# A change to a kernel

A Trainium2 kernel in Tile. Each change is traced through the code before it is run; then its result is given, and at the end why.

## The inputs

From the reference program:

~~~python
D_MODEL = 1024
BATCH = 1
SEQ = 128
DEPTH = 2
DEC_BATCH = 1
DEC_SEQ = 256
PAST_LEN = 128
GRID_W = 64
HEAD_DIM = 64
D_MIX = D_MODEL
GROUP_W = D_MIX // 4
H_A = GROUP_W // HEAD_DIM
H_B = GROUP_W // HEAD_DIM
KV_B = H_B // 2
H_C = GROUP_W // HEAD_DIM
KV_C = H_C // 2
D_HY = GROUP_W
HY_ORDER = 2
HY_IN = (HY_ORDER + 1) * D_HY
SHORT_CONV = 3
FILTER_EMB = 33
FILTER_FW = 64
HY_FAST_DECAY = 0.3
HY_SLOW_DECAY = 1.5
HY_TARGET = 0.01
D_FF = 256 * ((8 * D_MODEL // 3 + 255) // 256)
N_MOD = 9
MLSTM_CHUNK = 64
Q_BLOCK = 128
WINDOW = 128
ROPE_BASE = 10000.0
EPS = 1e-6
IN_SIZES = (GROUP_W, GROUP_W, GROUP_W, GROUP_W, 2 * H_A, 2 * H_A,
            GROUP_W, KV_B * HEAD_DIM, KV_B * HEAD_DIM,
            GROUP_W, KV_C * HEAD_DIM, KV_C * HEAD_DIM,
            HY_IN)
N_IN = sum(IN_SIZES)
F32 = jnp.float32
kernel_name = 'hybrid_diffusion_trunk_step'
_first_inputs = setup_inputs
_narrow_inputs = setup_inputs
~~~

The reference program's inputs, by name, type and shape:

~~~text
x_prompt: float32 [1, 128, 1024]
x_sample: float32 [1, 256, 1024]
state_mlstm_C: float32 [1, 2, 2, 4, 64, 64]
state_mlstm_n: float32 [1, 2, 2, 4, 64]
state_mlstm_m: float32 [1, 2, 2, 4]
cache_gattn_k: float32 [1, 2, 128, 2, 64]
cache_gattn_v: float32 [1, 2, 128, 2, 64]
cache_swa_k: float32 [1, 2, 128, 2, 64]
cache_swa_v: float32 [1, 2, 128, 2, 64]
c: float32 [1, 1024]
c_ctx: float32 [1024]
w_ada: float32 [2, 1024, 9216]
b_ada: float32 [2, 9216]
g_ff1: float32 [2, 1024]
w1_gate: float32 [2, 1024, 2816]
w1_up: float32 [2, 1024, 2816]
w1_down: float32 [2, 2816, 1024]
g_mix: float32 [2, 1024]
w_in: float32 [2, 1024, 2832]
b_gates: float32 [2, 16]
g_mlstm: float32 [2, 256]
g_qnorm: float32 [2, 64]
g_knorm: float32 [2, 64]
sinks: float32 [2, 4]
conv_w: float32 [2, 3, 768]
conv_b: float32 [2, 768]
filt_w1: float32 [2, 33, 64]
filt_b1: float32 [2, 64]
filt_w2: float32 [2, 64, 64]
filt_b2: float32 [2, 64]
filt_w3: float32 [2, 64, 256]
filt_b3: float32 [2, 256]
filt_freq: float32 [2, 64]
hyena_bias: float32 [2, 256]
w_out: float32 [2, 1024, 1024]
g_ff2: float32 [2, 1024]
w2_gate: float32 [2, 1024, 2816]
w2_up: float32 [2, 1024, 2816]
w2_down: float32 [2, 2816, 1024]
g_final: float32 [1024]
~~~

## The kernel

This version passes the check below. Parts that the changes do not touch are left out, as marked.

~~~python
import math
from contextlib import ExitStack
import numpy as np
import concourse.bass as bass
import concourse.tile as tile
from concourse import mybir
from concourse._compat import with_exitstack
F32 = mybir.dt.float32
F32R = mybir.dt.float32r
BF16 = mybir.dt.bfloat16
I32 = mybir.dt.int32
AF = mybir.ActivationFunctionType
ALU = mybir.AluOpType
AX = mybir.AxisListType
P = 128
DM = 1024
KD = DM // P
NP_, NS = 128, 256
NT = NP_ + NS
DEPTH = 2
# ... lines 21 to 23 left out
HD = 64
EPS = 1e-6
NEG = -1.0e30
CW = 256
KC = 4
# ... lines 29 to 33 left out
def make_constants():
# ... lines 35 to 60 left out
    half = 16
# ... lines 62 to 64 left out
    for part, pos in ((0, tok // 64), (1, tok % 64)):
# ... lines 66 to 83 left out
def trunk_kernel(ctx: ExitStack, tc: tile.TileContext, I: dict, C: dict, O: list):
    nc = tc.nc
    V, S, G, T = nc.vector, nc.scalar, nc.gpsimd, nc.tensor
    const = ctx.enter_context(tc.tile_pool(name="const", bufs=1))
# ... lines 88 to 92 left out
    sm = ctx.enter_context(tc.tile_pool(name="sm", bufs=2))
# ... lines 94 to 98 left out
    def small(name):
        return psm.tile([P, 512], F32, tag="sm", name=name)
# ... lines 101 to 112 left out
    def columns(name, loads):
        vrow = sm.tile([P, P], F32, tag="vrow", bufs=2, name="vrow" + name)
        r0 = 0
        for nm_, ap, n, eng in loads:
            eng.dma_start(out=vrow[r0:r0 + n, :], in_=ap)
            rows[nm_] = (name, r0)
            r0 += n
        def finish(pin=lambda ins: ins):
            t = const.tile([P, r0], F32, name="cols" + name)
            pv = small("pv" + name)
            pin(T.transpose(pv[:, :r0], vrow[:r0, :], ident[:r0, :r0]))
            pin(S.copy(t, pv[:, :r0]))
            ctile[name] = t
        return finish
# ... lines 127 to 129 left out
    def row128(ap):
        return ap.rearrange("l (k p) -> (l k) p", p=P)
    cols_c = columns("c", [("c", row128(I["c"]), 8, nc.sync), ("c_ctx", I["c_ctx"].rearrange("(k p) -> k p", p=P), 8, nc.scalar)])
    xst = flat(2, 3 * DM).rearrange("p (b d) -> p b d", b=3)
    for b in range(3):
        nc.sync.dma_start(out=xst[:, b, :], in_=I["x_prompt"][0] if b == 0 else I["x_sample"][0, (b - 1) * P:b * P, :])
    ident = cload("ident", [P, P], C["ident"], eng=nc.scalar)
    cols_b0 = columns("b0", [("b_ada0", row128(I["b_ada"][0:1]), 72, nc.scalar), ("g_ff1", row128(I["g_ff1"]), 16, nc.scalar)])
    ones = const.tile([P, P], F32, name="ones")
    V.memset(ones, 1.0)
    sc = const.tile([P, KD, 2], F32, name="sc")
# ... lines 141 to 144 left out
    G.memset(bmul, 1.0)
    def ada_bias(l):
        S.copy(badd[:, l, :], col(f"b_ada{l}", 0, 72))
        for i in range(3):
            p0 = (3 * i + 1) * KD
            S.activation(out=badd[:, l, p0:p0 + KD], in_=badd[:, l, p0:p0 + KD], func=AF.Identity, bias=1.0)
    def ada_gain(g, i):
        p0 = (3 * i + 1) * KD
        S.copy(bmul[:, :, p0:p0 + KD], col(g, 0, 16).rearrange("p (l k) -> p l k", l=DEPTH))
        if i != 1:
            G.memset(bmul[:, :, p0 + KD:p0 + 2 * KD], 0.5)
    def residual_in(acc, sqs):
        cols_c()
        S.activation(out=sc[:, :, 0], in_=col("c_ctx", 0, 8), func=AF.Silu)
        S.activation(out=sc[:, :, 1], in_=col("c", 0, 8), func=AF.Silu)
        for b in range(3):
            tb = slice(b * P, (b + 1) * P)
            sq = sqs[:, b, :].rearrange("p (k t) -> p k t", k=KD)
            for q in range(2):
                px = small(f"px{b}_{q}")
                for k in range(4):
                    T.transpose(px[:, k * P:(k + 1) * P], xst[:, b, (q * 4 + k) * P:(q * 4 + k + 1) * P], ident)
# ... lines 167 to 169 left out
            V.tensor_reduce(out=acc[:, tb], in_=sq.rearrange("p k t -> p t k"), axis=AX.X, op=ALU.add)
# ... lines 171 to 173 left out
    def rsqrt(a, shape, tag):
        y = sm.tile(shape, F32, tag=tag + "y", name=tag + "y")
        t = sm.tile(shape, F32, tag=tag + "t", name=tag + "t")
        ai, yi = a.bitcast(I32), y.bitcast(I32)
        V.tensor_scalar(out=yi, in0=ai, scalar1=1, scalar2=None, op0=ALU.logical_shift_right)
        V.tensor_scalar(out=yi, in0=yi, scalar1=-1.0, scalar2=float(0x5F3759DF), op0=ALU.mult, op1=ALU.add)
        for _ in range(3):
            V.tensor_tensor(out=t, in0=a, in1=y, op=ALU.mult)
            V.scalar_tensor_tensor(out=t, in0=t, scalar=-0.5, in1=y, op0=ALU.mult, op1=ALU.mult)
            V.scalar_tensor_tensor(out=y, in0=t, scalar=1.5, in1=y, op0=ALU.add, op1=ALU.mult)
# ... lines 184 to 192 left out
    def weights_split(st, nk, ncol, name):
# ... lines 194 to 196 left out
        split_ins[:] = [S.copy(hi[:, :n], st[:, :n]),
                        V.tensor_tensor(out=lo[:, :n], in0=st[:, :n], in1=hi[:, :n].bitcast(F32), op=ALU.subtract)]
        return (hi[:, :n].rearrange("p (k f) -> p k f", k=nk), lo[:, :n].rearrange("p (k f) -> p k f", k=nk))
    def prod3(out, lh, ll, rh, rl, start, stop):
        T.matmul(out, lhsT=lh, rhs=rh, start=start, stop=False)
        T.matmul(out, lhsT=lh, rhs=rl, start=False, stop=False)
        T.matmul(out, lhsT=ll, rhs=rh, start=False, stop=stop)
    def split(src, hi, lo):
        S.copy(hi, src)
        V.tensor_tensor(out=lo, in0=src, in1=hi.bitcast(F32), op=ALU.subtract)
    mod = const.tile([P, DEPTH, 72, 2], F32, name="mod")
    junk = const.tile([P, P], F32, name="junk")
    def mcol(l, part, s, k):
        return mod[:, l, part * KD + k, s:s + 1]
    def ada_load(w, l, kt, n):
        nc.sync.dma_start(out=w, in_=I["w_ada"][l][:, kt * P:(kt + n) * P].rearrange("(k p) f -> p k f", p=P))
    def ada_finish(l, kt, n, sums):
# ... lines 214 to 235 stand in the diff
        ada_load(w, l, kt, n)
        yield True
        acc = ada_acc()
        for k in range(KD):
# ... lines 240 to 246 stand in the diff
            turn[0] ^= 1
            return flat(2 * pair + turn[0], KD * n * P).rearrange("p (k f) -> p k f", k=KD)
        return stage
# ... lines 250 to 255 stand in the diff
            if self.units:
                g = ada_steps(*self.units.pop(0), self.stage)
                next(g)
                self.run.append(g)
        def __call__(self, steps):
            self.credit += steps
            while self.credit >= 1.0 and (self.run or self.units):
# ... lines 263 to 270 stand in the diff
                    self.start()
        def drain(self):
            while self.run or self.units:
                self(1.0)
    class Norm:
        def __init__(self, name, l=0, sh=0, scl=0, early=True, pair=0):
            self.name, self.l, self.sh, self.scl, self.early, self.pair = name, l, sh, scl, early, pair
            self.acc = sm.tile([P, NT], F32, tag="sqacc", bufs=1, name="acc" + name)
        def prep(self, k):
            if k == 0 and self.early:
                self.alloc_x()
            if k == 0:
                S.activation(out=self.acc, in_=x[k], func=AF.Square)
            else:
                sq = sm.tile([P, NT], F32, tag="nt", bufs=3, name="sq")
                S.activation(out=sq, in_=x[k], func=AF.Square)
                V.tensor_tensor(out=self.acc, in0=self.acc, in1=sq, op=ALU.add)
            if self.early:
                self.gained(k)
        def alloc_x(self):
            self.xh, self.xl = wide(2 * self.pair), wide(2 * self.pair + 1)
        def gained(self, k):
            t = sm.tile([P, NT], F32, tag="nt", bufs=3, name="nt")
            for s, (t0, n) in enumerate(STREAMS):
                S.activation(out=t[:, t0:t0 + n], in_=x[k][:, t0:t0 + n], func=AF.Identity, scale=mcol(self.l, self.scl, s, k))
            split(t, self.xh[:, k, :NT], self.xl[:, k, :NT])
        def rstd(self):
            return self.rms_root(self.rms_sum())
        def rms_sum(self):
            st = small("st" + self.name)
            for b in range(3):
                tb = slice(b * P, (b + 1) * P)
                T.matmul(st[:, b:b + 1], lhsT=self.acc[:, tb], rhs=ones[:, 0:1], start=True, stop=True)
            return st
        def rms_root(self, st):
            ms = sm.tile([P, 3], F32, tag="ms", name="ms")
            V.tensor_scalar(out=ms, in0=st[:, 0:3], scalar1=1.0 / DM, scalar2=EPS, op0=ALU.mult, op1=ALU.add)
            return rsqrt(ms, [P, 3], "nr")
        def shift_cols(self):
            b = mod[:, self.l, self.sh * KD:(self.sh + 1) * KD, :]
            split(b, self.xh[:, :, NT:XC], self.xl[:, :, NT:XC])
        def rbcast(self, r=None):
            r = r or self.rstd()
            dg = sm.tile([P, 3, P], F32, tag="dg", bufs=1, name="dg")
            V.tensor_tensor(out=dg, in0=bc(ident.unsqueeze(1), [P, 3, P]), in1=bc(r.unsqueeze(2), [P, 3, P]), op=ALU.mult)
            rb = small("rb" + self.name)
            T.matmul(rb[:, :NT], lhsT=ones, rhs=dg.rearrange("p b t -> p (b t)"), start=True, stop=True)
            self.r = sm.tile([P, NT], F32, tag="rbs", bufs=1, name="rbs")
            S.copy(self.r, rb[:, :NT])
# ... lines 320 to 327 left out
        def apply_k(self, k):
            t = sm.tile([P, NT], F32, tag="nt", bufs=3, name="nt")
            for s, (t0, n) in enumerate(STREAMS):
                tb, shift = slice(t0, t0 + n), mcol(self.l, self.sh, s, k)
                if k % 2:
                    if s == 0:
                        V.tensor_tensor(out=t, in0=x[k], in1=self.r, op=ALU.mult)
                    S.activation(out=t[:, tb], in_=t[:, tb], func=AF.Identity, scale=mcol(self.l, self.scl, s, k), bias=shift)
# ... lines 336 to 339 left out
                S.activation(out=self.hh[k][:, tb], in_=t[:, tb], func=AF.Identity, bias=shift)
                V.scalar_tensor_tensor(out=self.hl[k][:, tb], in0=t[:, tb], scalar=shift, in1=self.hh[k][:, tb].bitcast(F32), op0=ALU.add, op1=ALU.subtract)
    def resid(k, ps, l, part):
        for s, (t0, n) in enumerate(STREAMS):
            V.scalar_tensor_tensor(out=x[k][:, t0:t0 + n], in0=ps[:, t0:t0 + n], scalar=mcol(l, part, s, k),
                                   in1=x[k][:, t0:t0 + n], op0=ALU.mult, op1=ALU.add)
    SPLIT = 12
    def ffn(l, wg, wu, wd, gate, name, nm, nxt, units, mid=None, last=None, pre=None):
        with ExitStack() as pools:
            ht = pools.enter_context(tc.tile_pool(name="ht" + name, bufs=2, reuse_waits="tile"))
            ah, al = [], []
            def hid_tiles(i, f0, f1):
                hid = pools.enter_context(tc.tile_pool(name=f"hid{i}{name}", bufs=1, reuse_waits="tile"))
                for f in range(f0, f1):
                    for q, ts in (("h", ah), ("l", al)):
                        ts.append(hid.tile([P, NT], F32R, name=f"a{q}{f}"))
            hid_tiles(0, 0, SPLIT)
            up = Filler(units[0], stager(nm.pair))
            dn = Filler(units[1], stager(1 - nm.pair))
            ru = 8.0 * len(units[0]) / (4 * (KF // 2 - 2)) * 1.03
            rd = 8.0 * len(units[1]) / 24 * 1.03
# ... lines 361 to 363 left out
            def gate_up(j, kc):
                if (j, kc) not in ahead:
                    ahead[j, kc] = {q: weights(w_ap[l][kc * P:(kc + KC) * P, j * CW:(j + 1) * CW], KC, CW, f"{q}{name}{j}_{kc}")
                                    for q, w_ap in (("g", wg), ("u", wu))}
                return ahead[j, kc]
            joined = {}
            def join(p, m):
                sg, su, bt = ht.tile([P, NT], F32, tag="sg", name="sg"), ht.tile([P, NT], F32, tag="su", name="su"), ht.tile([P, 2, 2], F32, tag="bt", name="bt")
                for i, (q, t) in enumerate((("g", sg), ("u", su))):
                    if pre:
                        bt = pre["shift"][:, :, m, :]
                    else:
                        S.copy(bt[:, i, :], p[q][m][:, NT:XC])
# ... lines 377 to 471 left out
    def hyena_filters(fp):
# ... lines 473 to 504 left out
        yield
        cols_f(tc.keep_in_program_order)
        fr = col("filt_freq")
        def coarse(t, shape, magic, name):
            c = fp.tile(shape, F32, name=name + "c")
            f = fp.tile(shape, F32, name=name + "f")
            tc.keep_in_program_order(V.tensor_scalar(out=c, in0=t, scalar1=magic, scalar2=None, op0=ALU.add))
            V.tensor_scalar(out=c, in0=c, scalar1=magic, scalar2=None, op0=ALU.subtract)
            V.tensor_tensor(out=f, in0=t, in1=c, op=ALU.subtract)
# ... lines 514 to 516 left out
        pA, pB = small("fpsA"), small("fpsB")
        for l in range(DEPTH):
            r = slice(l * 64, (l + 1) * 64)
# ... lines 520 to 523 left out
        S.copy(sA, pA[:, :NT])
        S.copy(sB, pB[:, :NT])
        V.tensor_tensor(out=s1, in0=sA, in1=sB, op=ALU.add)
# ... lines 527 to 529 left out
        V.tensor_scalar(out=arg, in0=a1, scalar1=frc, scalar2=None, op0=ALU.mult)
# ... lines 531 to 537 left out
        yield
        ps2 = small("fps2")
        for l in range(DEPTH):
            r = slice(l * 64, (l + 1) * 64)
            T.matmul(ps2[r, :NT], lhsT=fw2[r, :], rhs=z1[r, :], start=True, stop=True)
        arg2, s2 = ftile("farg"), ftile("fs")
        V.tensor_scalar(out=s2, in0=ps2[:, :NT], scalar1=col("filt_b2"), scalar2=None, op0=ALU.add)
        V.tensor_scalar(out=arg2, in0=s2, scalar1=fr, scalar2=None, op0=ALU.mult)
# ... lines 546 to 549 left out
        yield
        for l in range(DEPTH):
            r = slice(l * 64, (l + 1) * 64)
            hb = fp.tile([P, 3, 256], F32, tag="hb", name=f"hb{l}")
            for b in range(3):
                p3 = small(f"fps3_{l}_{b}")
                T.matmul(p3[:, :256], lhsT=z2[r, b * P:(b + 1) * P], rhs=fw3[r, :], start=True, stop=True)
                V.tensor_tensor(out=hb[:, b, :], in0=p3[:, :256], in1=fb3[:, l, :], op=ALU.add)
            V.tensor_tensor(out=hb, in0=hb, in1=win, op=ALU.mult)
            for si, L, blks, nft in HPARTS:
                for f0, fn in nft:
                    yield
                    ph = small(f"ph{l}_{si}_{f0}")
                    forward_dft(ph, dftf, L, f0, fn, hb, blks, 256)
                    H = fp.tile([P, 512], F32, tag="Hst", bufs=1, name=f"H{l}_{si}_{f0}")
                    S.copy(H[:fn], ph[:fn, :])
                    hd = dram.tile([fn, 512], F32, name=f"Hd{l}_{si}_{f0}")
                    nc.gpsimd.dma_start(out=hd, in_=H[:fn])
                    Hd[l, si, f0] = hd
    def mixer_constants():
        K = {}
        wmask32 = sm.tile([P, 2 * P], F32, tag="nt", bufs=3, name="wmask32")
        nc.gpsimd.dma_start(out=wmask32, in_=C["wmask"])
        K["wmask"] = const.tile([P, 2 * P], BF16, name="wmask")
        tc.keep_in_program_order(S.copy(K["wmask"], wmask32))
        K["ident16"] = const.tile([P, P], BF16, name="ident16")
        tc.keep_in_program_order(S.copy(K["ident16"], ident))
        for nm_, ap, shape in (("gq", I["g_qnorm"], [P, DEPTH, HD]), ("gk", I["g_knorm"], [P, DEPTH, HD]),
                               ("sinks", I["sinks"], [P, DEPTH, 4])):
            K[nm_] = const.tile(shape, F32, name=nm_)
            nc.gpsimd.dma_start(out=K[nm_], in_=ap.partition_broadcast(P))
        tc.keep_in_program_order(V.tensor_scalar(out=K["gq"], in0=K["gq"], scalar1=0.125, scalar2=None, op0=ALU.mult))
        K["nsinks"] = const.tile([P, DEPTH, 4], F32, name="nsinks")
        tc.keep_in_program_order(V.tensor_scalar(out=K["nsinks"], in0=K["sinks"], scalar1=-1.0, scalar2=None, op0=ALU.mult))
        for nm_ in ("bi", "bf", "m0r"):
            K[nm_] = const.tile([GR, DEPTH], F32, name=nm_)
            G.memset(K[nm_], 0.0)
            for d in range(2):
                src = I["state_mlstm_m"][0][:, d, :] if nm_ == "m0r" else I["b_gates"][:, 4 * d + (8 if nm_ == "bf" else 0):][:, 0:4]
                nc.gpsimd.dma_start(out=K[nm_][d * GB:d * GB + 4, :], in_=src.rearrange("l h -> h l"), allow_slow_non_contiguous=True)
        return K
    GB = 32
    GR = GB + 4
    def mixer(l, K, nm, nxt, fill):
        win_l = I["w_in"][l]
        mxs = ExitStack()
        mx = mxs.enter_context(tc.tile_pool(name=f"mx{l}", bufs=1, reuse_waits="tile"))
        am = mxs.enter_context(tc.tile_pool(name=f"at{l}", bufs=1, reuse_waits="tile"))
        mes = ExitStack()
        ml = mes.enter_context(tc.tile_pool(name=f"ml{l}", bufs=1, reuse_waits="tile"))
        nm.shift_cols()
        gsml = ml.tile([P, 256], F32, name="gsml")
        nc.gpsimd.dma_start(out=gsml, in_=I["g_mlstm"][l:l + 1].partition_broadcast(P).rearrange("p o d -> p (o d)"))
        cmask = cload(f"cmask{l}", [P, 512], C["cmask"], mx)
        rope = cload(f"rope{l}", [P, 2, 2, HD], C["rope"].rearrange("(b p) a d -> p b a d", p=P), mx)
        def tok_major(ps, c0, name):
# ... lines 606 to 611 stand in the diff
                        kk = kc + k
                        T.matmul(ps[b], lhsT=hh[kk][:, tb], rhs=w[0][:, k, :], start=(kk == 0), stop=False)
                        T.matmul(ps[b], lhsT=hl[kk][:, tb], rhs=w[0][:, k, :], start=False, stop=False)
                        T.matmul(ps[b], lhsT=hh[kk][:, tb], rhs=w[1][:, k, :], start=False, stop=(kk == KD - 1))
        def head_rstd(src, nh, tag):
            ms = sm.tile([P, 3, nh], F32, tag=tag + "ms", bufs=1, name=tag + "ms")
            for b in range(3):
                sq = am.tile([P, 384], F32, tag="rt", bufs=2, name="hsq")
                S.activation(out=sq[:, :nh * HD], in_=src(b), func=AF.Square)
                V.tensor_reduce(out=ms[:, b, :], in_=sq[:, :nh * HD].rearrange("p (h d) -> p h d", h=nh), axis=AX.X, op=ALU.add)
            V.tensor_scalar(out=ms, in0=ms, scalar1=1.0 / HD, scalar2=EPS, op0=ALU.mult, op1=ALU.add)
            return rsqrt(ms, [P, 3, nh], tag)
        def to_cat(src, k0):
            for m in range(2):
                p = small("pcat")
                for b in range(3):
                    T.transpose(p[:, b * P:(b + 1) * P], src[:, b, m * P:(m + 1) * P], ident)
# ... lines 629 to 631 left out
        for i, c0 in enumerate((C_AQ, C_AK)):
            p = [mm(f"pqk{m}") for m in range(2)]
            for kc in range(0, KD, KC):
                w = weights(win_l[kc * P:(kc + KC) * P, c0:c0 + CW], KC, CW, f"aqk{l}{i}{kc}")
                if i == 0 and kc:
                    rr = nm.rstd()
                for k in range(KC) if kc and i == 0 else (None,):
                    for m in range(2):
                        for k_ in (range(KC) if k is None else (k,)):
                            kk = kc + k_
                            prod3(p[m][:, :XC], w[0][:, k_, m * P:(m + 1) * P], w[1][:, k_, m * P:(m + 1) * P], nm.xh[:, kk, :], nm.xl[:, kk, :], kk == 0, kk == KD - 1)
                if i == 0 and kc:
# ... lines 644 to 648 left out
        def qk_scaled():
            for i in range(4):
# ... lines 651 to 654 left out
                for s, (t0, n) in enumerate(STREAMS):
                    S.activation(out=qk[:, i, t0:t0 + n], in_=qk[:, i, t0:t0 + n], func=AF.Identity, bias=bt[:, s:s + 1], scale=c)
# ... lines 657 to 659 left out
        G.memset(gpad, 0.0)
        G.tensor_copy(out=gpad.rearrange("p (k g f) -> p k g f", k=KD, g=4)[:, :, :, 0:4], in_=gw.rearrange("p k (g f) -> p k g f", g=4))
        gwh, gwl = weights_split(gpad, KD, P, f"gates{l}")
        pg = small("gates")
# ... lines 664 to 666 left out
        def grow(tag):
            return ml.tile([GR, NT], F32, tag=tag, bufs=1 if tag == "ga" else 2, name="g" + tag)
        fg, la, Br, ar, Mr = (grow(t) for t in ("E", "E", "nb", "ga", "nb"))
        S.copy(fg, pg[64:64 + GR, :NT])
        V.tensor_scalar(out=fg, in0=fg, scalar1=K["bf"][:, l:l + 1], scalar2=None, op0=ALU.add)
        V.scalar_tensor_tensor(out=la, in0=fg, scalar=-1.0, in1=fg, op0=ALU.mult, op1=ALU.min)
        S.activation(out=la, in_=la, func=AF.Exp)
        S.activation(out=la, in_=la, func=AF.Ln, bias=1.0)
        V.scalar_tensor_tensor(out=fg, in0=fg, scalar=0.0, in1=la, op0=ALU.min, op1=ALU.subtract)
        def scan(o, i, inits, **ops):
            for r in (slice(0, GB), slice(GB, GR)):
                for (t0, n), init in zip(STREAMS, inits):
                    f = lambda t: t[r, t0:t0 + n] if r.start == 0 else t[r, t0:t0 + n][:, ::-1]
                    one = lambda: bc(ones[r, 0:1], [r.stop - r.start, n])
                    V.tensor_tensor_scan(out=f(o), data0=f(i) if o is Mr else one(), data1=f(i), initial=init if isinstance(init, float) else init[r], **ops)
        scan(Br, fg, (0.0, 0.0), op0=ALU.mult, op1=ALU.add)
        V.scalar_tensor_tensor(out=ar, in0=pg[0:GR, :NT], scalar=K["bi"][:, l:l + 1], in1=Br, op0=ALU.add, op1=ALU.subtract)
        scan(Mr, ar, (0.0, K["m0r"][:, l:l + 1]), op0=ALU.max, op1=ALU.max)
        mrd = dram.tile([8, NT], F32, name=f"mrd{l}")
        for d in range(2):
            nc.gpsimd.dma_start(out=mrd[d * 4:d * 4 + 4, :], in_=Mr[d * GB:d * GB + 4, :])
        mt, wr = grow("E"), grow("E")
# ... lines 689 to 695 stand in the diff
        for i, t in enumerate((ar, em, wr)):
            for b in range(3):
                T.transpose(pr[:, (3 * i + b) * GR:(3 * i + b + 1) * GR], t[:, b * P:(b + 1) * P], ident[:GR, :GR])
        gt = mx.tile([P, 3, 3, 8], F32, name="gt")
        prv = pr[:, 0:9 * GR].rearrange("p (i b g) -> p i b g", i=3, b=3)
        for d in range(2):
            for i in range(3):
                S.copy(gt[:, i, :, d * 4:d * 4 + 4], prv[:, i, :, d * GB:d * GB + 4])
        at, emt, wi = gt[:, 0], gt[:, 1], gt[:, 2, 1:3]
        pvo = [mm(f"pvo{b}") for b in range(3)]
        tok_major(pvo, C_AV, f"avo{l}")
        va = ml.tile([P, 3, 4, HD + 1], F32, name="va")
        so = ml.tile([P, 3, 256], F32, name="so")
        G.memset(va[:, :, :, HD:HD + 1], 1.0)
        for b in range(3):
            S.copy(va[:, b, :, 0:HD], pvo[b][:, 0:256].rearrange("p (h d) -> p h d", h=4))
        for b in range(3):
            S.activation(out=so[:, b, :], in_=pvo[b][:, 256:512], func=AF.Sigmoid)
        V.tensor_tensor(out=so, in0=so, in1=bc(gsml.unsqueeze(1), [P, 3, 256]), op=ALU.mult)
        Cn = ml.tile([P, 2, 2, HD + 1], F32, name="Cn")
        for d in range(2):
            for par in range(2):
                nc.gpsimd.dma_start(out=Cn[par * 64:par * 64 + 64, d, :, 0:HD],
                                    in_=I["state_mlstm_C"][0, l, d].rearrange("(hh par) d e -> par d hh e", par=2)[par])
                nc.gpsimd.dma_start(out=Cn[par * 64:par * 64 + 64, d, :, HD:HD + 1],
                                    in_=I["state_mlstm_n"][0, l, d].rearrange("(hh par) (d o) -> par d hh o", par=2, o=1)[par],
                                    allow_slow_non_contiguous=True)
        scP = ml.tile([P, 4, P], F32, name="scP")
        for par in range(2):
            pP = small("pP")
            r = slice(par * 64, par * 64 + 64)
            for c in range(2):
                T.matmul(pP[:, c * P:(c + 1) * P], lhsT=qk[r, 2 + c, 0:NP_], rhs=qk[r, c, 0:NP_], start=True, stop=True)
            S.copy(scP[:, par::2, :], pP[:, 0:256].rearrange("p (h t) -> p h t", h=2))
        kS = ml.tile([P, 4, HD], F32, name="kS")
        pk = small("pk")
        for m in range(2):
            T.transpose(pk[:, m * P:(m + 1) * P], qk[:, 2 + m, 0:NP_], ident)
        S.copy(kS, pk[:, 0:256].rearrange("p (h d) -> p h d", h=4))
        kw = ml.tile([P, 2, 4, HD], F32, name="kw")
        hs = ml.tile([P, 3, 256], F32, name="hs")
        for h in range(4):
            r, c = slice((h % 2) * 64, (h % 2) * 64 + 64), h // 2
            pS = small("pS")
# ... lines 740 to 743 left out
            for d in range(2):
                g = d * 4 + h
                nb = ml.tile([P, NT], F32, tag="nb", bufs=2, name="nb")
                nc.gpsimd.dma_start(out=nb, in_=mrd[g].partition_broadcast(P))
                E = ml.tile([P, 512], F32, tag="E", bufs=2, name="E")
                a = lambda b: at[:, b, g:g + 1]
                tsw = nb[:, NP_:NT].rearrange("p (b t) -> p b t", b=2)[:, ::-1, :]
                md = cmask[:, 128:256] if d == 0 else cmask[:, 256:384]
                def diff(o, i, bias, mask):
                    V.scalar_tensor_tensor(out=o, in0=i, scalar=bias, in1=mask, op0=ALU.subtract, op1=ALU.add)
                two = lambda ap: ap.rearrange("p (b t) -> p b t", b=2)
                diff(E[:, 0:128], nb[:, 0:NP_], a(0), md)
                if d == 0:
                    diff(two(E[:, 128:384]), tsw, a(1), two(cmask[:, 0:256]))
                    diff(E[:, 384:512], nb[:, 256:384], a(2), md)
                else:
                    diff(E[:, 128:256], nb[:, 128:256], a(1), md)
# ... lines 761 to 765 left out
                po = small("poq")
# ... lines 767 to 773 left out
                G.memset(num[:, 0, :], 0.0)
                V.tensor_tensor(out=num[:, 1:3, :], in0=po[:, 195:325].rearrange("p (b e) -> p b e", b=2),
                                in1=bc(wi[:, :, g:g + 1], [P, 2, HD + 1]), op=ALU.mult)
                V.tensor_tensor(out=num, in0=po[:, 0:195].rearrange("p (b e) -> p b e", b=3), in1=num, op=ALU.add)
# ... lines 778 to 784 left out
                else:
                    V.tensor_tensor(out=num[:, :, 0:HD], in0=num[:, :, 0:HD], in1=bc(den.unsqueeze(2), [P, 3, HD]), op=ALU.mult)
                    V.tensor_tensor(out=hv, in0=hv, in1=num[:, :, 0:HD], op=ALU.add)
        rh = head_rstd(lambda b: hs[:, b, :], 4, "mh")
        V.tensor_tensor(out=so, in0=so, in1=hs, op=ALU.mult)
        V.tensor_tensor(out=hs.rearrange("p b (h d) -> p (b h) d", h=4), in0=so.rearrange("p b (h d) -> p (b h) d", h=4),
                        in1=bc(rh.rearrange("p b h -> p (b h)").unsqueeze(2), [P, 12, HD]), op=ALU.mult)
        to_cat(hs, 0)
        for d in range(2):
            pc = small("pc")
# ... lines 795 to 797 left out
            S.copy(cs, pc[:HD, 0:260].rearrange("p (h e) -> p h e", h=4))
            nc.gpsimd.dma_start(out=O[2][0, l, d].rearrange("h d e -> d h e"), in_=cs[:, :, 0:HD])
            nc.gpsimd.dma_start(out=O[3][0, l, d].rearrange("h (d o) -> d h o", o=1), in_=cs[:, :, HD:HD + 1], allow_slow_non_contiguous=True)
        def attention(grp):
# ... lines 802 to 804 left out
            kc = am.tile([P, 2 * HD], F32, tag="kc", name="kc")
# ... lines 806 to 912 left out
        def hyena_in(m):
            ps = {}
            for g in (1, 2, 0):
                c0 = C_DU + g * 256 + m * P
                w = weights(win_l[:, c0:c0 + P], KD, P, f"du{l}{m}{g}")
                fill(6)
# ... lines 919 to 923 left out
            for g in (1, 2, 0):
                t6 = 2 * g + m
                u = hy.tile([P, UW], F32, tag="hu", bufs=2, name="hu")
                for c in (0, 129, 386):
                    G.memset(u[:, c:c + 1], 0.0)
                for t0, n, o0 in SEGS:
                    S.copy(u[:, o0:o0 + n], ps[g][:, t0:t0 + n])
# ... lines 931 to 933 left out
                V.tensor_scalar(out=o[:, 1:1 + n], in0=u[:, 1:1 + n], scalar1=cw(1), scalar2=col("conv_b", l * 6 + t6), op0=ALU.mult, op1=ALU.add)
                V.scalar_tensor_tensor(out=o[:, 1:1 + n], in0=u[:, 0:n], scalar=cw(0), in1=o[:, 1:1 + n], op0=ALU.mult, op1=ALU.add)
                V.scalar_tensor_tensor(out=o[:, 1:1 + n], in0=u[:, 2:2 + n], scalar=cw(2), in1=o[:, 1:1 + n], op0=ALU.mult, op1=ALU.add)
# ... lines 937 to 939 left out
        def hyena(m, uc):
            Hs = {}
            for key in ((0, 0), (1, 0), (1, 128)):
                hd = Hd[l, key[0], key[1]]
                Hs[key] = hy.tile([P, 2, P], F32, tag=f"Hs{key[0]}_{key[1]}", name="Hs")
# ... lines 945 to 947 left out
            pz = small("pz")
            for b, t0 in enumerate((1, 130, 258)):
                T.transpose(pz[:, b * P:(b + 1) * P], z[:, t0:t0 + P], ident)
            S.copy(zt, pz[:, :NT].rearrange("p (b c) -> p b c", b=3))
            yt = {}
            for si, L, blks, nft in HPARTS:
                for f0, fn in nft:
                    pX = small("pX")
# ... lines 956 to 962 left out
                    Y = hy.tile([P, 2, P], F32, tag=f"Y{si}_{f0}", name="Y")
                    V.tensor_tensor(out=Y[:fn, 0, :], in0=pa[:fn, 0, :], in1=pa[:fn, 1, :], op=ALU.subtract)
                    V.tensor_tensor(out=Y[:fn, 1, :], in0=pb[:fn, 0, :], in1=pb[:fn, 1, :], op=ALU.add)
                    yt[si, f0] = Y
            py = small("py")
# ... lines 968 to 973 left out
            for t0, n, o0 in SEGS:
                V.scalar_tensor_tensor(out=yd[:, t0:t0 + n], in0=z[:, o0:o0 + n], scalar=col("hy_b", l * 2 + m), in1=py[:, t0:t0 + n], op0=ALU.mult, op1=ALU.add)
# ... lines 976 to 979 left out
        fill.drain()
        for q in range(2):
            p = [mm(f"pwo{m}") for m in range(4)]
            for i, k0 in enumerate((0, 2, 4, 6)):
                w = weights(I["w_out"][l][k0 * P:(k0 + 2) * P, q * 512:(q + 1) * 512], 2, 512, f"wo{l}{q}{k0}")
# ... lines 985 to 993 left out
    def units(l, k0, k1):
        return [(l, k, min(3, k1 - k)) for k in range(k0, k1, 3)]
    n0 = Norm("a0", 0, 0, 1)
    p0 = {"g": [mm(f"pg{m}") for m in range(2)], "u": [mm(f"pu{m}") for m in range(2)]}
    p0["shift"] = sm.tile([P, 2, 2, 2], F32, tag="shift", bufs=1, name="shift")
    K = {}
    def start(sp):
        w0, wa = {}, {}
        def load_ada(part, cc):
            wa[part, cc] = sp.tile([P, KD, CW], F32, tag="w", name="wst0")
            ada_load(wa[part, cc], 0, part * KD + 2 * cc, 2)
        rows_ = {}
        def ada_pe(part, cc):
            for _ in ada_pe_halves(part, cc):
                pass
        def ada_pe_halves(part, cc):
            pr = small("adar")
            for k in range(KD):
# ... lines 1012 to 1018 stand in the diff
            pm = small("adat")
            for m in range(2):
                T.transpose(pm[:, 2 * m:2 * m + 2], rows_[part, cc][:, m * P:(m + 1) * P], ident[:2, :2])
            ada_finish(0, part * KD + 2 * cc, 2, pm[:, :4])
        def gained(k0, k1):
            for k in range(k0, k1):
                n0.gained(k)
        def applied(cc):
            for k in (2 * cc, 2 * cc + 1):
                n0.apply_k(k)
        def applied(cc):
            ks = (2 * cc, 2 * cc + 1)
            ts = [sm.tile([P, NT], F32, tag="nt", bufs=3, name="nt") for _ in ks]
            for k, t in zip(ks, ts):
                for s, (t0, n) in enumerate(STREAMS):
                    tb = slice(t0, t0 + n)
                    V.scalar_tensor_tensor(out=t[:, tb], in0=x[k][:, tb], scalar=mcol(0, n0.scl, s, k), in1=n0.r[:, tb], op0=ALU.mult, op1=ALU.mult)
            for k, t in zip(ks, ts):
                for s, (t0, n) in enumerate(STREAMS):
                    S.activation(out=n0.hh[k][:, t0:t0 + n], in_=t[:, t0:t0 + n], func=AF.Identity, bias=mcol(0, n0.sh, s, k))
            for k, t in zip(ks, ts):
                for s, (t0, n) in enumerate(STREAMS):
                    tb = slice(t0, t0 + n)
                    V.scalar_tensor_tensor(out=n0.hl[k][:, tb], in0=t[:, tb], scalar=mcol(0, n0.sh, s, k), in1=n0.hh[k][:, tb].bitcast(F32), op0=ALU.add, op1=ALU.subtract)
        def products(cc):
            for k in (2 * cc, 2 * cc + 1):
                for m in range(2):
                    for q in "gu":
                        w = w0[q, k // KC]
                        prod3(p0[q][m][:, :NT], w[0][:, k % KC, m * P:(m + 1) * P], w[1][:, k % KC, m * P:(m + 1) * P],
                              n0.xh[:, k, :NT], n0.xl[:, k, :NT], k == 0, k == KD - 1)
        def load_w(kc):
            for q in "gu":
                w0[q, kc] = weights_load(I["w1_gate" if q == "g" else "w1_up"][0][kc * KC * P:(kc + 1) * KC * P, 0:CW], KC, CW, f"pre{q}{kc}")
        def load_next():
            return {q: weights_load(I["w1_gate" if q == "g" else "w1_up"][0][0:KC * P, CW:2 * CW], KC, CW, f"pre1{q}") for q in "gu"}
        def split_next(st):
            p0["ahead"] = {(1, 0): {q: weights_split(st[q], KC, CW, f"pre1{q}") for q in "gu"}}
        def split_w(kc):
            for q in "gu":
                w0[q, kc] = weights_split(w0[q, kc], KC, CW, f"pre{q}{kc}")
        def ada_dve(part, cc):
            acc = ada_acc()
            for k in range(KD):
                ada_product(acc, wa[part, cc], 2, k)
                yield
            ada_reduce(acc, 0, part * KD + 2 * cc, 2)
            yield
        def shift_rows():
            sh = sp.tile([P, KD, 34], F32, tag="sh", bufs=1, name="sh")
            shr = sp.tile([P, KD, 34], F32R, tag="shr", bufs=1, name="shr")
            G.memset(sh, 0.0)
            fold = sp.tile([34, 2], F32, tag="fold", bufs=1, name="fold")
            G.memset(fold, 0.0)
            S.copy(fold[0:2, :], ident[0:2, 0:2])
# ... lines 1074 to 1085 stand in the diff
                        for n, h in ((34, 0), (2, 1)) if k < KD - 1 else ((2, 1), (34, 0)):
                            T.matmul(pr[:n, i * CW:(i + 1) * CW], lhsT=shr[:, k, 0:n], rhs=w[h][:, k % KC, :], start=(i == 0 and k == 0 and h == 0), stop=(i == 1 and k == KD - 1 and h == 0))
                if kc == 0:
                    yield
            row = sp.tile([34, 2 * CW], F32, tag="shrow", bufs=1, name="shrow")
            S.copy(row, pr[:34, :])
            pm = small("shcol")
            for i in range(4):
                T.matmul(pm[:, 2 * i:2 * i + 2], lhsT=row[:, i * P:(i + 1) * P], rhs=fold, start=True, stop=True)
            S.copy(p0["shift"], pm[:, 0:8].rearrange("p (q m s) -> p q m s", q=2, m=2))
            yield
        load_ada(1, 0)
        load_ada(1, 1)
        load_w(0)
        load_ada(1, 2)
        load_ada(1, 3)
        load_w(1)
        residual_in(n0.acc, flat(3, 3 * DM).rearrange("p (b d) -> p b d", b=3))
        n0.alloc_x()
        n0.alloc_h()
        for cc in range(4):
            load_ada(0, cc)
# ... lines 1108 to 1113 stand in the diff
        ada_pe_finish(1, 0)
        st = n0.rms_sum()
        gained(0, 2)
        next(a11)
        r = n0.rms_root(st)
        ada_pe_finish(1, 1)
# ... lines 1120 to 1159 stand in the diff
    filters = hyena_filters(fps.enter_context(tc.tile_pool(name="filt", bufs=1, side="right", reuse_waits="tile")))
    next(filters)
# ... lines 1162 to 1167 stand in the diff
                pass
            fps.close()
    def later():
        pin = tc.keep_in_program_order
# ... lines 1172 to 1184 stand in the diff
        nm, nx = nx, Norm(f"b{l}", l, 6, 7, pair=1 - nx.pair)
        mixer(l, K, nm, nx, Filler(plan["m", l], small_stage))
        nm = nx
        nx = Norm("a1", 1, 0, 1, pair=nm.pair) if l == 0 else Norm("fin", early=False, pair=nm.pair)
        ffn(l, I["w2_gate"], I["w2_up"], I["w2_down"], 8, f"b{l}", nm, nx, plan["b", l])
        nm = nx
    gfin = wst.tile([P, WCH], F32, tag="wst", name="gfin")
    nc.gpsimd.dma_start(out=gfin, in_=I["g_final"].unsqueeze(0).partition_broadcast(P).rearrange("p o d -> p (o d)"))
    r = nm.rstd()
    for b in range(3):
        y = wst.tile([P, WCH], F32, tag="wst", name=f"y{b}")
        for q in range(2):
            p = small("pfin")
            for k in range(4):
                T.transpose(p[:, k * P:(k + 1) * P], x[q * 4 + k][:, b * P:(b + 1) * P], ident)
# ... lines 1200 to 1202 left out
_INS = ['x_prompt', 'x_sample', 'state_mlstm_C', 'state_mlstm_n', 'state_mlstm_m',
        'cache_gattn_k', 'cache_gattn_v', 'cache_swa_k', 'cache_swa_v', 'c', 'c_ctx',
        'w_ada', 'b_ada', 'g_ff1', 'w1_gate', 'w1_up', 'w1_down', 'g_mix', 'w_in', 'b_gates',
# ... lines 1206 to 1210 left out
def kernel(**inputs):
# ... lines 1212 to 1214 left out
    arrays, ins, consts, outs = {}, {}, {}, []
    for name in _INS:
        a = np.ascontiguousarray(inputs[name])
        arrays[f"in_{name}_dram"] = a
        ins[name] = nc.dram_tensor(f"in_{name}_dram", a.shape, mybir.dt.from_np(a.dtype), kind="ExternalInput").ap()
    for name, a in make_constants().items():
        a = np.ascontiguousarray(a)
        arrays[f"const_{name}_dram"] = a
        consts[name] = nc.dram_tensor(f"const_{name}_dram", a.shape, mybir.dt.from_np(a.dtype), kind="ExternalInput").ap()
    for i, shape in enumerate(_OUTS):
        outs.append(nc.dram_tensor(f"out_{i}_dram", shape, F32, kind="ExternalOutput").ap())
    with tile.TileContext(nc) as tc:
        trunk_kernel(tc, ins, consts, outs)
    r = _run(nc, [arrays], core_ids=[0])
    return tuple(r.results[0][f"out_{i}_dram"] for i in range(len(_OUTS)))
~~~

## The check

Each version is built for the chip and then run in the instruction-level simulator with its race detector on. The run must end, and the outputs must be finite and agree with the reference within bounds. A version can fail by a data race, a semaphore race, a deadlock, NaN or inf, wrong values, a read of memory that it has not written, or a refusal by the build. The simulator fills memory that was never written with NaN and refuses most reads of bytes that still belong to an earlier tile. Tile gives a tile its slot at its first write; tiles of one tag take their slots in the order in which the code first writes them, while other ready work may be reordered; a deadlock over slots is found when the kernel is built.

## Change 1, to the kernel above

~~~diff
--- before.py
+++ after.py
@@ -214,22 +214,39 @@
         mp = mod[:, l, kt:kt + n, :]
         V.tensor_tensor(out=mp, in0=sums.rearrange("p (k s) -> p k s", s=2), in1=bc(badd[:, l, kt:kt + n].unsqueeze(2), [P, n, 2]), op=ALU.add)
         V.tensor_tensor(out=mp, in0=mp, in1=bc(bmul[:, l, kt:kt + n].unsqueeze(2), [P, n, 2]), op=ALU.mult)
+    last_step = [None]
     def ada_product(acc, w, n, k):
         for s in range(2):
             if k == 0:
-                V.tensor_scalar(out=acc[:, s, :n * P], in0=w[:, 0, :], scalar1=sc[:, 0, s:s + 1], scalar2=None, op0=ALU.mult)
+                last_step[0] = V.tensor_scalar(out=acc[:, s, :n * P], in0=w[:, 0, :], scalar1=sc[:, 0, s:s + 1], scalar2=None, op0=ALU.mult)
             else:
-                V.scalar_tensor_tensor(out=acc[:, s, :n * P], in0=w[:, k, :], scalar=sc[:, k, s:s + 1], in1=acc[:, s, :n * P], op0=ALU.mult, op1=ALU.add)
+                last_step[0] = V.scalar_tensor_tensor(out=acc[:, s, :n * P], in0=w[:, k, :], scalar=sc[:, k, s:s + 1], in1=acc[:, s, :n * P], op0=ALU.mult, op1=ALU.add)
     def ada_acc():
         return sm.tile([P, 2, 3 * P], F32, tag="adacc", bufs=2, name="adacc")
-    def ada_reduce(acc, l, kt, n):
+    def ada_reduce_now(acc, l, kt, n):
         pm = sm.tile([P, 6], F32, tag="adasum", bufs=2, name="adasum")
         for s in range(2):
             pt = small(f"ada{l}_{kt}")
             for m in range(n):
                 T.transpose(pt[:, m * P:(m + 1) * P], acc[:, s, m * P:(m + 1) * P], ident)
             for m in range(n):
-                S.activation(out=junk, in_=pt[:, m * P:(m + 1) * P], func=AF.Identity, accum_out=pm[:, 2 * m + s:2 * m + s + 1])
+                S.activation(out=junk[:, 0:P], in_=pt[:, m * P:(m + 1) * P], func=AF.Identity, accum_out=pm[:, 2 * m + s:2 * m + s + 1])
+        ada_finish(l, kt, n, pm[:, :2 * n])
+    def ada_reduce(acc, l, kt, n):
+        c = n * P
+        fold = sm.tile([P, 3 * P], F32, tag="adfold", bufs=1, name="adfold")
+        nc.gpsimd.dma_start(out=fold[0:64, :c], in_=acc[64:128, 0, :c])
+        nc.gpsimd.dma_start(out=fold[64:128, :c], in_=acc[0:64, 1, :c])
+        for s in range(2):
+            h = slice(64 * s, 64 * s + 64)
+            G.tensor_tensor(out=fold[h, :c], in0=acc[h, s, :c], in1=fold[h, :c], op=ALU.add)
+        yield False
+        pm = sm.tile([P, 6], F32, tag="adasum", bufs=2, name="adasum")
+        pt = small(f"ada{l}_{kt}")
+        for m in range(n):
+            T.transpose(pt[:, m * P:(m + 1) * P], fold[:, m * P:(m + 1) * P], ident)
+        for m in range(2 * n):
+            S.activation(out=junk[:, 0:64], in_=pt[:, m * 64:(m + 1) * 64], func=AF.Identity, accum_out=pm[:, m:m + 1])
         ada_finish(l, kt, n, pm[:, :2 * n])
     def ada_steps(l, kt, n, stage):
         w = stage(n)
@@ -240,7 +257,9 @@
             ada_product(acc, w, n, k)
             if k < KD - 1:
                 yield True
-        ada_reduce(acc, l, kt, n)
+        red = ada_reduce(acc, l, kt, n)
+        next(red)
+        yield red
     def stager(pair):
         turn = [0]
         def stage(n):
@@ -250,6 +269,7 @@
     def small_stage(n):
         return wst.tile([P, WCH], F32, tag="wst", name="wada").rearrange("p (k f) -> p k f", k=KD)
     class Filler:
+        late = []
         def __init__(self, units, stage):
             self.units, self.stage, self.run, self.credit = list(units), stage, [], 0.0
         def start(self):
@@ -263,8 +283,18 @@
                 self.credit -= 1.0
                 while len(self.run) < 2 and self.units:
                     self.start()
-                if next(self.run[0], None) is None:
+                red = next(self.run[0])
+                if red is not True:
                     self.run.pop(0)
+                    self.late.append([6, red])
+                self.flush(1)
+        def flush(self, steps):
+            for t in list(self.late):
+                t[0] -= steps
+                if t[0] < 0:
+                    self.late.remove(t)
+                    with tc.issue_after(last_step[0].ins):
+                        next(t[1], None)
         def begin(self):
             for _ in range(2):
                 if len(self.run) < 2:
@@ -606,6 +636,7 @@
             for kc in range(0, KD, 2):
                 w = weights(win_l[kc * P:(kc + 2) * P, c0:c0 + 512], 2, 512, f"{name}{kc}")
                 fill(6)
+                fill.flush(99)
                 for b in range(3):
                     tb = slice(b * P, (b + 1) * P)
                     for k in range(2):
@@ -689,7 +720,7 @@
         V.tensor_tensor(out=mt, in0=Mr, in1=Br, op=ALU.add)
         for d, t in ((0, NP_ - 1), (1, 0)):
             nc.gpsimd.dma_start(out=O[4][0, l, d].rearrange("(h o) -> h o", o=1), in_=mt[d * GB:d * GB + 4, t:t + 1], allow_slow_non_contiguous=True)
-        em = grow("nb")
+        em = mt
         S.activation(out=em, in_=mt, func=AF.Exp, scale=-1.0)
         S.activation(out=wr, in_=Mr, func=AF.Exp, scale=-1.0, bias=K["m0r"][:, l:l + 1])
         pr = small("prow")
@@ -1012,7 +1043,7 @@
                 if k == KD // 2:
                     yield
                 T.matmul(pr[:2, :CW], lhsT=sc[:, k, :], rhs=wa[part, cc][:, k, :], start=(k == 0), stop=(k == KD - 1))
-            rows_[part, cc] = sm.tile([2, CW], F32, tag="adarow", bufs=2, name="adarow")
+            rows_[part, cc] = sp.tile([2, CW], F32, tag="adarow", bufs=2, name="adarow")
             S.copy(rows_[part, cc], pr[:2, :CW])
             yield
         def ada_pe_finish(part, cc):
@@ -1074,12 +1105,11 @@
             S.copy(fold[32:34, :], ident[32:34, 32:34])
             yield
             pr = small("shrow")
+            b = mod[:, 0, 0:KD, :]
+            S.copy(shr[:, :, 0:2], b)
+            V.tensor_tensor(out=sh[:, :, 32:34], in0=b, in1=shr[:, :, 0:2].bitcast(F32), op=ALU.subtract)
+            S.copy(shr[:, :, 2:34], sh[:, :, 2:34])
             for kc in range(0, KD, KC):
-                b = mod[:, 0, kc:kc + KC, :]
-                at = slice(kc, kc + KC)
-                S.copy(shr[:, at, 0:2], b)
-                V.tensor_tensor(out=sh[:, at, 32:34], in0=b, in1=shr[:, at, 0:2].bitcast(F32), op=ALU.subtract)
-                S.copy(shr[:, at, 2:34], sh[:, at, 2:34])
                 for i, q in enumerate("gu"):
                     for k in range(kc, kc + KC):
                         w = w0[q, k // KC]
@@ -1108,6 +1138,10 @@
         next_w = load_next()
         shift = shift_rows()
         next(shift)
+        def steps(g, n):
+            for _ in range(n):
+                next(g)
+        a00, a01 = ada_dve(0, 0), ada_dve(0, 1)
         ada_pe(1, 0)
         a11 = ada_pe_halves(1, 1)
         next(a11)
@@ -1120,40 +1154,42 @@
         split_w(0)
         ada_pe(1, 2)
         gained(2, 4)
+        split_w(1)
         products(0)
         ada_pe_finish(1, 2)
-        split_w(1)
+        steps(a00, 1)
         gained(4, 6)
         ada_pe(1, 3)
+        steps(a00, 1)
         ada_pe_finish(1, 3)
-        a00 = ada_dve(0, 0)
-        for _ in range(KD // 2):
-            next(a00)
-        gained(6, 8)
         products(1)
+        steps(a00, 1)
+        gained(6, 7)
+        steps(a00, 1)
+        gained(7, 8)
+        steps(a00, 4)
+        ada_pe(0, 2)
+        steps(a01, 2)
+        next(a00)
+        ada_pe_finish(0, 2)
+        products(2)
+        steps(a01, 2)
         n0.rbcast(r)
-        for _ in range(KD // 2):
-            next(a00)
-        ada_pe(0, 1)
-        next(a00)
-        ada_pe_finish(0, 1)
-        ada_pe(0, 2)
+        steps(a01, 4)
+        ada_pe(0, 3)
+        next(a01)
+        ada_pe_finish(0, 3)
+        products(3)
         next(shift)
+        applied(0)
+        applied(1)
         split_next(next_w)
-        ada_pe_finish(0, 2)
-        ada_pe(0, 3)
-        applied(0)
-        ada_pe_finish(0, 3)
-        products(2)
-        applied(1)
         next(shift)
-        products(3)
         applied(2)
         applied(3)
     cols_m = columns("m", [("conv_w", I["conv_w"].rearrange("l j (k p) -> (l j k) p", p=P), 36, nc.gpsimd),
                            ("conv_b", row128(I["conv_b"]), 12, nc.gpsimd), ("hy_b", row128(I["hyena_bias"]), 4, nc.gpsimd),
                            ("g_mix", row128(I["g_mix"]), 16, nc.gpsimd), ("g_ff2", row128(I["g_ff2"]), 16, nc.gpsimd)])
-    cols_b1 = columns("b1", [("b_ada1", row128(I["b_ada"][1:2]), 72, nc.gpsimd)])
     with tc.tile_pool(name="start", bufs=6, reuse_waits="tile") as sp, tc.manual_schedule():
         start(sp)
     fps = ExitStack()
@@ -1162,6 +1198,8 @@
     def between(j, half):
         if j == 0:
             later()
+        if j == 3 and not half:
+            latest()
         next(filters, None)
         if j == SPLIT // 2 - 1 and half:
             for _ in filters:
@@ -1172,13 +1210,16 @@
         cols_m(pin)
         ada_gain("g_mix", 1)
         ada_gain("g_ff2", 2)
-        cols_b1(pin)
+        b1.append(columns("b1", [("b_ada1", row128(I["b_ada"][1:2]), 72, nc.gpsimd)]))
+        K.update(mixer_constants())
+    b1 = []
+    def latest():
+        b1[0](tc.keep_in_program_order)
         ada_bias(1)
-        K.update(mixer_constants())
     nm = n0
-    plan = {("a", 0): (units(0, 16, 43), units(0, 43, 64)), ("m", 0): [],
+    plan = {("a", 0): (units(0, 16, 46), units(0, 46, 64)), ("m", 0): [],
             ("b", 0): (units(0, 64, 72) + units(1, 0, 18), units(1, 18, 36)),
-            ("a", 1): (units(1, 36, 54), units(1, 54, 72)), ("m", 1): [], ("b", 1): ([], [])}
+            ("a", 1): (units(1, 36, 57), units(1, 57, 72)), ("m", 1): [], ("b", 1): ([], [])}
     for l in range(DEPTH):
         nx = Norm(f"m{l}", l, 3, 4, pair=nm.pair)
         ffn(l, I["w1_gate"], I["w1_up"], I["w1_down"], 2, f"a{l}", nm, nx, plan["a", l], between if l == 0 else None, pre=p0 if l == 0 else None)
~~~

### Trace

1. Hunks in order.
- `ada_product` records its instruction in `last_step[0]`.
- `ada_reduce` is renamed `ada_reduce_now`. A new `ada_reduce` has a `yield False` inside and uses an SBUF tile of tag `adfold` (bufs 1), two DMAs, GpSimd adds, one PSUM `small` tile and `adasum`.
- `ada_steps` yields the reduction object. `Filler` gains `late` and `flush`.
- `tok_major` calls `fill.flush(99)`.
- `em = mt` replaces a tile of tag `nb`.
- `rows_` moves from pool `sm` to `sp`.
- `shift_rows` makes `shr` and `sh` for all of KD at once.
- `start` is reordered: `a00` and `a01` are both `ada_dve`, and `ada_pe(0, 1)` disappears.
- `cols_b1` and `ada_bias(1)` move later. `plan` gets new unit bounds.

2. New `ada_reduce` arithmetic. For s=0, `fold[0:64]` receives `acc[64:128, 0]` and adds `acc[0:64, 0]`. For s=1, `fold[64:128]` receives `acc[0:64, 1]` and adds `acc[64:128, 1]`. After the transpose of block m, columns m*128..m*128+63 hold s=0 and the next 64 hold s=1. The loop over `2 * n` slices of 64 writes `pm[:, 2m+s]`, which matches `rearrange("p (k s) -> p k s", s=2)`. GpSimd touches SBUF only, and both inputs of each add start at the same partition. The layout holds.

3. Who drives the generator inside `Filler`? `ada_steps` does `red = ada_reduce(...)`, `next(red)`, `yield red`. The first `next` runs to `yield False`, so the DMAs and adds are issued. `__call__` sees `red is not True`, pops the run and appends `[6, red]`. `flush` later calls `next(t[1], None)`, which runs the transposes and `ada_finish`. The steps before it yield True: one after the load, then k=0..6, and at k=7 the object. This path is complete.

4. Are late entries ever left behind? `drain` stops when `run` and `units` are empty, so up to two entries can stay. `late` is a class list, so the next Filler's steps lower their counts, and `fill.flush(99)` in `tok_major` empties it during the mixer. Units up to 64 in layer 0 have their tail in parts 6 and 7, which are first used after the mixer begins. In layer 1 the tail up to 72 is part 8, also flushed there. `last_step[0]` has been set by `start` by then. On the printed lines this closes.

5. `adfold` has one slot. A second `fold` is first written by DMA after the earlier fold's readers, the transposes, which may come six steps later. Two units running together end about a step or more apart, so the second DMA could be queued before the first one's transposes. Those transposes need only the first fold's adds, PE, ident and a PSUM slot, and `issue_after` ties them to a product of an earlier point only on an engine that matches. No cycle is visible, though the queue order on GpSimd deserves suspicion: the adds of the second fold wait for its DMA, which waits for the first fold's transposes, and these wait for the first fold's adds, already earlier in the queue. The chain runs backwards in program order only.

6. `em = mt`: the Exp reads and writes `mt` in place. The DMA to `O[4]` reads `mt` first, and Tile tracks that write-after-read. Tag `E` order is fg, la, mt, wr. The uses of fg end with `scan(Br, fg, ...)`. Those of `mt` end with the transposes into `pr`, before the head loop's E. The slot order is sound.

7. `start`, the counts. `ada_dve` yields after each of k=0..7 and then once after its reduction. For `a00` the steps are 1+1+1+1+4 = 8, then `next(a00)` reaches the ninth part. For `a01` they are 2+2+4 = 8, then `next(a01)`. So each `next` reaches the line `ada_reduce(acc, 0, part * KD + 2 * cc, 2)`. Tag `w` has 6 slots for 8 loads; the seventh takes the slot of `wa[1, 0]`, whose reader `ada_pe(1, 0)` runs at the start.

8. What does that ninth part do now? The body of `ada_dve` is printed, and no hunk falls on it: the neighbouring hunks, `-1012,7 +1043,7` and `-1074,12 +1105,11`, both carry offset 31. Its call is a bare statement on `ada_reduce`. After the change that function contains `yield False`, so calling it only builds a generator object, which is discarded. No DMA, add, transpose or `ada_finish` is emitted. `ada_reduce_now`, which would do the work at once, has no caller in the printed lines.

9. Which bytes stay unwritten? `a00` was to give kt=0, n=2 and `a01` kt=2, n=2, so `mod[:, 0, 0:4, :]`. Could another writer cover them? `ada_pe_finish(0, 2)` and `(0, 3)` write kt 4..5 and 6..7. Part 1 writes 8..15. `plan` starts at `units(0, 16, 46)`. The old `ada_pe(0, 1)` is gone. The declaration of `mod` is followed by no memset in the printed lines. So kt 0..3 of layer 0 are written by nobody.

10. Who reads them first? After `products(3)`, `next(shift)` resumes after the first yield: `b = mod[:, 0, 0:KD, :]`, then `S.copy(shr[:, :, 0:2], b)`. All eight k are read, four of them unwritten. `mod` belongs to `const`, a pool open for the whole kernel, so no earlier tile owned these bytes; they hold the simulator's NaN fill. The copy feeds matmuls into `pr`, and `p0["shift"]` carries it into `bt` of `join`. `applied(0)` reads them too, as `bias=mcol(0, n0.sh, s, k)` with sh=0, k=0,1, and `applied(1)` with k=2,3.

11. Remaining places. `shr[:, :, 2:34]` takes `sh`, which is memset before and subtracted in 32:34, so it is fully written. `split_w(1)` now precedes `products(0)` and still comes before its use in `products(2)`. `b1` is filled in `later` at j=0 and used in `latest` at j=3, before any layer 1 unit of `("b", 0)`. None of these meets a fault earlier.

12. Weighing. The missing reduction does not depend on the schedule: the two calls emit nothing, and the shift columns of the first four feature blocks are read unwritten in `start`. Nothing seen in the build steps stops it earlier. The first event should be the read of never-written `mod` bytes in `S.copy(shr[:, :, 0:2], b)`; if the simulator lets it through, the same fault shows as NaN. Forecast: it fails by a read of unwritten memory.

Verdict before the run: it reads memory that it has not written, or goes out of bounds (chance of passing: 3 in 100).

### Result

The version read memory that it had not written, or went out of bounds.

~~~text
RuntimeError: Attempt to read data for sbuf tensor mod_103 (id: 15) accessed memory that's partially uninitialized
~~~

## Why change 1 failed

Another version passed the same check. Against the failing version:

~~~diff
--- before.py
+++ after.py
@@ -1093,7 +1093,7 @@
             for k in range(KD):
                 ada_product(acc, wa[part, cc], 2, k)
                 yield
-            ada_reduce(acc, 0, part * KD + 2 * cc, 2)
+            ada_reduce_now(acc, 0, part * KD + 2 * cc, 2)
             yield
         def shift_rows():
             sh = sp.tile([P, KD, 34], F32, tag="sh", bufs=1, name="sh")
~~~

Change 1 puts `yield False` into `ada_reduce`, so a call only creates a generator. `ada_dve`, which no hunk touches, still calls `ada_reduce(acc, 0, part * KD + 2 * cc, 2)` as a bare statement. The object is dropped, and no DMA, add, transpose or `ada_finish` is emitted.

`a00` and `a01` therefore never write `mod[:, 0, 0:2, :]` and `mod[:, 0, 2:4, :]`. `ada_pe_finish(0, 2)` and `(0, 3)` do write kt 4 to 7. In `shift_rows`, `b = mod[:, 0, 0:KD, :]` followed by `S.copy(shr[:, :, 0:2], b)` reads kt 0 to 7, half of them written. That fits "partially uninitialized" on `mod_103`. The message does not name the instruction, so this copy is the likely reader; `mcol(0, n0.sh, s, k)` in `applied` comes later and names one column at a time.

In the passing kernel the bare call was safe because `ada_reduce` was an ordinary function. The repair calls `ada_reduce_now`, which reduces at once and reaches `ada_finish`: a cure, not a silencing.

The deciding rule is Python's, seen in the code: calling a function that contains `yield` runs none of its body. On a chip (not run) the shift columns would hold leftover bytes, so the outputs would be harmed.

The trace in hindsight. Step 8 decided it: it saw that the unprinted-in-diff call site now discards a generator. Steps 9 and 10 correctly followed that to kt 0 to 3 and the copy.

Step 5 is false in "the second DMA could be queued before the first one's transposes", for units of one `Filler`: only `self.run[0]` is stepped, each unit takes 8 steps, and an entry `[6, red]` is flushed on the seventh `flush(1)`, six calls after its own, so the earlier fold is finished first.

Step 4's "up to two entries can stay" is wrong for the same reason: one `Filler` leaves at most one.

The result settles who writes `mod`. The pass of the repaired version shows that `adfold`, `em = mt` and `late` get through the check.

To carry over. When a change adds `yield` to a helper that was called as a plain function, look for every call site, including those outside the diff, and check that each one drives the generator before the bytes it should write are read.
